# Transformer layer: latent attention, convolution branch, expert-choice MoE, final norm

A Trainium2 kernel in raw Bass, and a series of changes to it. Each change is traced through the code, then its result is given.

The kernel runs one layer over 512 sample and 128 prompt tokens, with one instruction stream per engine and semaphores as the only order between streams. After attention, convolution and output projection, `residual` and `norm` treat five token tiles in the order `[4, 0, 1, 2, 3]`: `x` is stored to `acc_d`, and the normalised tile, double-buffered in `xn2`, is stored to `hn_d` under one semaphore per store. The router's affinities give each of 16 experts 80 token rows (`idxc`) and their weights (`gates`). For each expert `pool` gathers rows of `hn_d` into `xg`, `pe` transposes them and runs the gate, up and down matmuls from six weight slots that `sp` refills, and the scalar and vector engines apply the activation, the modulation and the gates. `pool` then accumulates `yw` into `acc_d`, one expert's scatter after another, and a final norm follows.

## The inputs

The reference program's inputs, by name, type and shape:

~~~text
x_prompt: float32 [1, 128, 1024]
x_sample: float32 [1, 512, 1024]
cache_ckv: float32 [1, 1, 256, 256]
cache_krope: float32 [1, 1, 256, 32]
c: float32 [1, 1024]
c_ctx: float32 [1024]
w_mod: float32 [1, 1024, 6144]
b_mod: float32 [1, 6144]
attn_norm_g: float32 [1, 1024]
w_in: float32 [1, 1024, 2080]
q_norm_g: float32 [1, 768]
w_q_up: float32 [1, 768, 768]
kv_norm_g: float32 [1, 256]
w_kv_up: float32 [1, 256, 1024]
conv_w: float32 [1, 31, 512]
conv_b: float32 [1, 512]
conv_ln_g: float32 [1, 512]
conv_ln_b: float32 [1, 512]
w_out: float32 [1, 1024, 1024]
ffn_norm_g: float32 [1, 1024]
w_router: float32 [1, 1024, 16]
w_gate: float32 [1, 16, 1024, 1024]
w_up: float32 [1, 16, 1024, 1024]
w_down: float32 [1, 16, 1024, 1024]
final_norm_g: float32 [1024]
~~~

## The kernel

This version passes the check below. Parts that the changes do not touch are left out, as marked.

~~~python
from contextlib import ExitStack
import concourse.bass as bass
from concourse import mybir
F32 = mybir.dt.float32
U32 = mybir.dt.uint32
ALU = mybir.AluOpType
ACT = mybir.ActivationFunctionType
AX = mybir.AxisListType.X
P = 128
D = 1024
KD = D // P
NS, NP = 512, 128
NT = NS + NP
TT = NT // P
CTX = 256
NK = CTX + NT
KS = CTX + NS
H, DN, DR, DV = 8, 64, 32, 64
DQK = DN + DR
QR, KR, CC, W = 768, 256, 512, 31
QC, KC, CT = QR // P, KR // P, CC // P
GRID = 64
E, F = 16, 1024
CS, CP = 2 * NS // E, 2 * NP // E
C = CS + CP
EPS = 1e-6
PAD = (W - 1) // 2
GW = PAD + NS + PAD + NP + PAD
CW = NS + PAD + NP
CP0 = NS + PAD
V_C, V_CCTX, V_AG, V_FG, V_QG, V_KG, V_CB, V_LG, V_LB, V_BM = 0, 8, 16, 24, 32, 38, 40, 44, 48, 52
VR = V_BM + 48
NMOD = 6
HALF = 12
SLOT = 4 * F
SLOTS = 6
def layer(nc, x_prompt, x_sample, cache_ckv, cache_krope, c, c_ctx, w_mod, b_mod, attn_norm_g, w_in,
# ... lines 38 to 40 left out
    with ctx:
        def sb(name, n, dt=F32):
            return ctx.enter_context(nc.sbuf_tensor(name, [P, n], dt))
        def sem(name):
            return ctx.enter_context(nc.semaphore(name))
# ... lines 46 to 48 left out
        V = ring[:, 4608:4608 + 7 * 512].rearrange("p (t n) -> p t n", t=7)
# ... lines 50 to 57 left out
        QT = xr[:, :].rearrange("p (h n) -> p h n", h=H)
# ... lines 59 to 66 left out
        PT = hr[:, 0:1536].rearrange("p (b n) -> p b n", b=2)
        On = hr[:, 1536:4096].rearrange("p (t n) -> p t n", t=TT)
        xn2 = hr[:, 0:2048].rearrange("p (b n) -> p b n", b=2)
        gtmp = hr[:, 2048:3072].rearrange("p (b n) -> p b n", b=2)
        h2T = hr[:, 3072:5120].rearrange("p (b k n) -> p b k n", b=2, k=KD)
# ... lines 72 to 95 left out
        cact = sb("cond_silu", 16)[:, :].rearrange("p (g k) -> p g k", g=2)
        modc = sb("modulation", 96)[:, :].rearrange("p (m g) -> p m g", g=2)
        A1 = sb("scale1", 16)[:, :].rearrange("p (k g) -> p k g", g=2)
        A2 = sb("scale2", 16)[:, :].rearrange("p (k g) -> p k g", g=2)
        ss = sb("sum_squares", 8)
        rs = sb("rstd", 8)
        rq = sb("rstd_q", 8)
        mx = sb("row_max", 2)
        nb = sb("exp_bias", 2)
        psm = sb("exp_sum", 2)
        rin = sb("exp_sum_inv", 2)
        wr = sb("w_router", KD * E)[:, :].rearrange("p (k n) -> p k n", k=KD)
        aff = sb("affinity", 2 * E)[:, :].rearrange("p (b n) -> p b n", b=2)
        affn = sb("affinity_n", 2 * E)[:, :].rearrange("p (b n) -> p b n", b=2)
        sm = sb("router_stats", 8)
        idxf = sb("choice_f", E)
        idxc = sb("choice", E, U32)
        gates = sb("gates", E)
        xg = wkr[:, 0:D]
        yw = wkr[:, D:2 * D]
        xsT = gvr[:, 0:KD * C].rearrange("p (k n) -> p k n", k=KD)
        eh = gvr[:, 640:640 + KD * C].rearrange("p (k n) -> p k n", k=KD)
        esil = gvr[:, 1280:1280 + KD * C].rearrange("p (k n) -> p k n", k=KD)
        A2f = gvr[:, 1920:1920 + KD * C].rearrange("p (k n) -> p k n", k=KD)
        S2f = ckr[:, 0:KD * C].rearrange("p (k n) -> p k n", k=KD)
        G2f = ckr[:, 640:640 + KD * C].rearrange("p (k n) -> p k n", k=KD)
        yT = wikr[:, 0:KD * C].rearrange("p (k n) -> p k n", k=KD)
        xmod = wikr[:, 640:640 + KD * C].rearrange("p (k n) -> p k n", k=KD)
        fgb = wikr[:, 1280:1280 + D]
        affT = kr[0:E, 0:NT]
        topv = ckr[0:E, 1280:1280 + C]
        topi = ckr[0:E, 1360:1360 + C].bitcast(U32)
        topf = ckr[0:E, 1440:1440 + C]
        diag = ckr[:, 1520:1520 + 256].rearrange("p (b n) -> p b n", b=2)
        ost = wikr[:, 1536:1536 + 288]
        ps = ctx.enter_context(nc.psum_tensor("ps", [P, 8 * 512], F32))
        def bank(b, lo=0, hi=512, p=P, p0=0):
            return ps[p0:p, b * 512 + lo:b * 512 + hi]
        acc_d = nc.dram_tensor("residual", [NT, D], F32, kind="Internal").ap()
        hn_d = nc.dram_tensor("normed", [NT, D], F32, kind="Internal").ap()
        names = """ld_small ld_cache ld_x0 ld_x1 ld_x2 ld_x3 ld_x4 ld_glu ld_winq ld_winkv ld_wkv ld_wq ld_wout
        ld_router ld_fg vecT_ps vecT_sb cact_ok sqx rstdx_s rstdx xn_ok mod_ps mod1 mod2 a1_ok hT_ps hTa hTd
        tr_ctx ctx_sb glu_pad glu_mul conv_ops conv_done pj ev sq_ok qst kvs kvs_r kvr ckv_ok rotk krt kT_rope
        rk_step wq_ok rotq rq_step rope_a ln_mean ln_d ln_sq ln_var ln_s ln_r ln_n ln_out qs_s qs_r qu_done
        nk_ps nk_sb out_kv diag_ok g1_ps g1_sb s_ps smax nb_ok exp_ok t_ps pta ptd pv_ps rin_ok o_ok at_ps ata atd
        op_ps g1m x1_ok x1sq x1s x1r x1n out_x1 out_hn0 out_hn1 out_hn2 out_hn3 out_hn4 xt_ps h2a h2d lg_ps lmax lexp lrec affn_ok aff_ps affT_ok
        topk sel sel_ps sel_sb full_ok sm_free a2_ok
        gath xt2_ps xm1 xs_ok a_ps u_ps sil h_ok y_ps yT_ok yt_ps yw_ok scat
        ld_acc0 ld_acc1 ld_acc2 ld_acc3 ld_acc4 fsq fsr frec fin_ok out_y gcol_ok""".split()
        s = {n: sem(n) for n in names}
        wmod_ld = [sem(f"wmod_ld{j}") for j in range(4)]
        slot_ld = [sem(f"slot_ld{j}") for j in range(SLOTS)]
        block = ctx.enter_context(nc.Block())
        wmod_v = w_mod[0].rearrange("(k p) n -> p k n", p=P)
        win_v = w_in[0].rearrange("(k p) n -> p k n", p=P)
        wm_buf = [wm_a, wm_c, wm_h, wm_a] + [[wm_c, wm_x, wm_a][j % 3] for j in range(8)]
        wm_sem = [0, 1, 2, 0] + [[1, 3, 0][j % 3] for j in range(8)]
        wm_cnt = [16 * (wm_sem[:j + 1].count(wm_sem[j])) for j in range(HALF)]
        wm_prev = [max([i for i in range(j) if wm_sem[i] == wm_sem[j]], default=None) for j in range(HALF)]
        def rope_units(u):
            return 4 * (u // 5) + min(u % 5, 4)
        @block.sync
        def _(sp):
            def load_mod(j):
                if wm_prev[j] is not None:
                    sp.wait_ge(s["mod_ps"], wm_prev[j] + 1)
                sp.dma_start(wm_buf[j], wmod_v[:, :, 512 * j:512 * j + 512]).then_inc(wmod_ld[wm_sem[j]], 16)
            def load_heads(dst, src, chunks, a, b, done):
                for k in range(chunks):
                    rows = src[0, k * P:(k + 1) * P, :].rearrange("p (h f) -> p h f", h=H)
                    for lo, w, col in ((0, a, 0), (a, b, H * a)):
                        sp.dma_start(dst[:, k, col:col + H * w].rearrange("p (h f) -> p h f", h=H),
                                     rows[:, :, lo:lo + w]).then_inc(done, 16)
# ... lines 169 to 192 left out
            def slots(e, wait):
                for n in range(SLOTS):
                    w = [w_gate, w_gate, w_up, w_up, w_down, w_down][n]
                    wait(n)
                    dst = ring[:, n * SLOT:(n + 1) * SLOT].rearrange("p (k n) -> p k n", k=4)
                    src = w[0, e].rearrange("(k p) n -> p k n", p=P) if isinstance(e, int) else \
                        w[0, bass.ds(e, 1)].rearrange("o (k p) n -> p (o k) n", p=P)
                    sp.dma_start(dst, src[:, 4 * (n % 2):4 * (n % 2) + 4, :]).then_inc(slot_ld[n], 16)
            def wait_first(n):
                if n == 0:
                    sp.wait_ge(s["pv_ps"], H * TT)
                if n == 4:
                    sp.wait_ge(s["op_ps"], TT)
            slots(0, wait_first)
            with sp.Fori(1, E) as e:
                slots(e, lambda n: sp.wait_ge(s[["a_ps", "u_ps", "y_ps"][n // 2]], e))
            sp.wait_ge(s["scat"], 16 * E)
            for t in range(TT):
                sp.dma_start(x[:, t, :], acc_d[t * P:(t + 1) * P, :]).then_inc(s[f"ld_acc{t}"], 16)
            for t in range(TT):
                sp.wait_ge(s["fin_ok"], t + 1)
# ... lines 214 to 218 left out
        def _(pe):
# ... lines 220 to 258 left out
            def q_stat(i):
                pe.wait_ge(s["sq_ok"], i + 1)
                if i == 0:
                    pe.wait_ge(s["ctx_sb"], 1)
                for t in range(TT):
                    last = mm(bank(4, t, t + 1), sq[:, i % 3, t * P:(t + 1) * P], ones[:, 0:1],
                              start=(i == 0 and t == 0), stop=(i == QC - 1), skip_group_check=True)
                last.then_inc(s["qst"], 1)
            for i in range(17):
# ... lines 268 to 275 left out
                for lo, hi, b in ((0, NS, 2 * (i % 2)), (NS, NT, 2 * (i % 2) + 1)):
                    for k in range(KD):
# ... lines 278 to 282 left out
                        else:
                            M = P if i < 16 else DR
# ... lines 285 to 358 left out
            def scores(u):
                h, t = divmod(u, TT)
                if u >= 2:
                    pe.wait_ge(s["exp_ok"], u - 1)
                b = 2 * (u % 2)
                q = QT[0:DQK, h, t * P:(t + 1) * P]
                if t < 4:
                    mm(bank(b), q, kT[0:DQK, h, 0:512], start=True, stop=True)
                    mm(bank(b + 1, 0, KS - 512), q, kT[0:DQK, h, 512:KS], start=True, stop=True).then_inc(s["s_ps"], 1)
                else:
                    mm(bank(b, 0, NP), q, kT[0:DQK, h, KS:NK], start=True, stop=True).then_inc(s["s_ps"], 1)
# ... lines 370 to 405 left out
            def out_proj(i):
                t = order[i]
                if i >= 2:
                    pe.wait_ge(s["g1m"], 2 * (i - 1))
                for n in range(2):
                    for k in [4, 5, 6, 7, 0, 1, 2, 3]:
                        o = CP0 if t == 4 else t * P
                        m = mixA[:, k, t * P:(t + 1) * P] if k < 4 else mixC[:, k - 4, o:o + P]
                        last = mm(bank(2 * (i % 2) + n), m, wout[:, k, n * 512:(n + 1) * 512],
                                  start=(k == 4), stop=(k == 3))
                last.then_inc(s["op_ps"], 1)
            def x_to_features(i):
                pe.wait_ge(s["x1n"], i + 1)
                if i >= 1:
                    pe.wait_ge(s["h2a"], 4 * i)
                    pe.wait_ge(s["h2d"], 4 * i)
                for k in range(KD):
                    last = tr(bank(4 + k // 4, (k % 4) * P, (k % 4 + 1) * P), xn2[:, i % 2, k * P:(k + 1) * P], ident)
                last.then_inc(s["xt_ps"], 1)
            def router(i):
                pe.wait_ge(s["h2a"], 4 * (i + 1))
                pe.wait_ge(s["h2d"], 4 * (i + 1))
                if i >= 1:
                    pe.wait_ge(s["lexp"], i)
                for k in range(KD):
                    last = mm(bank(6, 0, E), h2T[:, i % 2, k, :], wr[:, k, :], start=(k == 0), stop=(k == KD - 1))
                last.then_inc(s["lg_ps"], 1)
            def aff_transpose(i):
                pe.wait_ge(s["affn_ok"], i + 1)
                if i >= 1:
                    pe.wait_ge(s["affT_ok"], i)
                tr(bank(7, 0, P, E), affn[:, i % 2, :], ident).then_inc(s["aff_ps"], 1)
            pe.wait_ge(s["ata"], 2)
            pe.wait_ge(s["atd"], 2)
# ... lines 440 to 458 left out
            tr(bank(5, E, 2 * E, C), topv, ident[0:E, 0:E]).then_inc(s["sel_ps"], 1)
            pe.wait_ge(s["sel_sb"], 2)
            with pe.Fori(0, E) as e:
                pe.wait_ge(s["gath"], e * 16 + 16)
                for k in range(KD):
                    last = tr(bank(6 + k // 4, (k % 4) * C, (k % 4 + 1) * C), xg[0:C, k * P:(k + 1) * P],
                              ident[0:C, 0:C])
                last.then_inc(s["xt2_ps"], 1)
                pe.wait_ge(s["xs_ok"], e + 1)
                for m, (b0, done) in enumerate(((0, s["a_ps"]), (2, s["u_ps"]), (4, s["y_ps"]))):
                    if m == 2:
                        pe.wait_ge(s["h_ok"], e + 1)
                    pe.wait_ge(slot_ld[2 * m], e * 16 + 16)
                    pe.wait_ge(slot_ld[2 * m + 1], e * 16 + 16)
# ... lines 473 to 478 left out
                    last.then_inc(done, 1)
                pe.wait_ge(s["yT_ok"], e + 1)
                for k in range(KD):
                    last = tr(bank(6 + k // 4, (k % 4) * P, (k % 4 + 1) * P, C), yT[:, k, :], ident)
                last.then_inc(s["yt_ps"], 1)
                pe.wait_ge(s["yw_ok"], e + 1)
        @block.scalar
        def _(act):
            A = nc.scalar.activation
# ... lines 488 to 504 left out
            act.wait_ge(s["gcol_ok"], 1)
            A(rs[:, 0:TT], ss[:, 0:TT], ACT.Sqrt, scale=1.0 / D, bias=ss[:, 5:6]).then_inc(s["rstdx_s"], 1)
            act.wait_ge(s["a1_ok"], 1)
            for k in range(0, KD, 2):
# ... lines 509 to 512 left out
            for i in range(17):
# ... lines 514 to 521 left out
                elif i < 8:
# ... lines 523 to 525 left out
                    A(gluv[:, cc, PAD:PAD + NS], bank(b), ACT.Copy)
                    A(gluv[:, cc, 2 * PAD + NS:2 * PAD + NT], bank(b + 1, 0, NP), ACT.Copy).then_inc(s["ev"], 1)
                elif i < 14:
                    A(qlat[:, i - 8, 0:NS], bank(b), ACT.Copy)
                    A(qlat[:, i - 8, NS:NT], bank(b + 1, 0, NP), ACT.Copy).then_inc(s["ev"], 1)
                elif i < 16:
                    A(ckvT[:, i - 14, CTX:KS], bank(b), ACT.Copy)
                    A(ckvT[:, i - 14, KS:NK], bank(b + 1, 0, NP), ACT.Copy).then_inc(s["ev"], 1)
                else:
                    A(kr[0:DR, CTX:KS], bank(b, 0, 512, DR), ACT.Copy)
                    A(kr[0:DR, KS:NK], bank(b + 1, 0, NP, DR), ACT.Copy).then_inc(s["ev"], 1)
            act.wait_ge(s["qst"], QC)
            A(rq[:, 0:TT], bank(4, 0, TT), ACT.Sqrt, scale=1.0 / QR, bias=ss[:, 5:6]).then_inc(s["qs_s"], 1)
            act.wait_ge(s["kvs"], 1)
            A(sq[:, 2, 0:NS], bank(5), ACT.Sqrt, scale=1.0 / KR, bias=ss[:, 5:6]).then_inc(s["kvs_r"], 1)
            A(sq[:, 2, NS:NT], bank(6, 0, NP), ACT.Sqrt, scale=1.0 / KR, bias=ss[:, 5:6]).then_inc(s["kvs_r"], 1)
            for i in range(6):
                b = 2 * ((17 + i) % 2)
# ... lines 544 to 554 left out
            for i in range(4):
                b = 2 * ((23 + i) % 2)
                act.wait_ge(s["pj"], 24 + i)
                for a in range(2):
                    A(kT[0:DN, 2 * i + a, 0:512], bank(b, 0, 512, DN * (a + 1), DN * a), ACT.Copy)
                    last = A(kT[0:DN, 2 * i + a, 512:NK], bank(b + 1, 0, NK - 512, DN * (a + 1), DN * a), ACT.Copy)
                last.then_inc(s["ev"], 1)
            act.wait_ge(s["ln_var"], 1)
            A(rv[:, 0:NS], bank(5), ACT.Sqrt, scale=1.0 / CC, bias=ss[:, 5:6]).then_inc(s["ln_s"], 1)
            A(rv[:, NS:CW], bank(6, 0, CW - NS), ACT.Sqrt, scale=1.0 / CC, bias=ss[:, 5:6]).then_inc(s["ln_s"], 1)
            for r in range(2):
                act.wait_ge(s["rq_step"], 3 * (r + 1))
                for j in range(4):
                    A(QT[DN:DQK, 4 * r + j, :], qr[DR * j:DR * (j + 1), r, :], ACT.Copy).then_inc(s["rope_a"], 1)
            for t in range(7):
                act.wait_ge(s["pj"], 28 + t)
                A(V[:, t, :], bank(2 * ((27 + t) % 2)), ACT.Copy).then_inc(s["ev"], 1)
            for k in range(CT):
                act.wait_ge(s["ln_n"], k + 1)
                for lo, hi in ((0, NS), (CP0, CW)):
                    A(mixC[:, k, lo:hi], mixC[:, k, lo:hi], ACT.Silu, scale=vec[:, V_LG + k:V_LG + k + 1],
                      bias=vec[:, V_LB + k:V_LB + k + 1]).then_inc(s["ln_out"], 1)
            for n in range(4):
                b = [5, 6, 4, 7][n]
                act.wait_ge(s["g1_ps"], 4 * (n + 1))
                A(g1b[:, n // 2, (n % 2) * 512:(n % 2 + 1) * 512], bank(b), ACT.Copy).then_inc(s["g1_sb"], 1)
            def exps(u):
                h, t = divmod(u, TT)
                n = KS if t < 4 else NP
                act.wait_ge(s["nb_ok"], u + 1)
                if u >= 2:
                    act.wait_ge(s["t_ps"], u - 1)
                    act.wait_ge(s["rin_ok"], u - 1)
                b = 2 * (u % 2)
                A(Pb[:, u % 2, 0:n], bank(b, 0, n), ACT.Exp, scale=rq[:, t:t + 1], bias=nb[:, u % 2:u % 2 + 1],
                  accum_out=psm[:, u % 2:u % 2 + 1]).then_inc(s["exp_ok"], 1)
            exps(0)
            for u in range(H * TT):
                if u + 1 < H * TT:
                    exps(u + 1)
                act.wait_ge(s["t_ps"], u + 1)
                if u >= 2:
                    act.wait_ge(s["pv_ps"], u - 1)
                n = 512 if u % TT < 4 else NP
                A(PT[:, u % 2, 0:n], bank(4, 0, n), ACT.Copy).then_inc(s["pta"], 1)
            for k in (0, 2):
                act.wait_ge(s["at_ps"], k + 1)
                A(mixA[:, k, 0:NS], bank(0), ACT.Copy)
                A(mixA[:, k, NS:NT], bank(1, 0, NP), ACT.Copy).then_inc(s["ata"], 1)
            order = [4, 0, 1, 2, 3]
            def norm(i):
                t = order[i]
                act.wait_ge(s["x1_ok"], 2 * (i + 1))
                A(g1b_junk, x[:, t, :], ACT.Square, accum_out=ss[:, t:t + 1]).then_inc(s["x1sq"], 1)
                act.wait_ge(s["x1sq"], i + 1)
                A(rs[:, t:t + 1], ss[:, t:t + 1], ACT.Sqrt, scale=1.0 / D, bias=ss[:, 5:6]).then_inc(s["x1s"], 1)
                act.dma_start(acc_d[t * P:(t + 1) * P, :], x[:, t, :]).then_inc(s["out_x1"], 16)
                act.wait_ge(s["x1n"], i + 1)
                act.dma_start(hn_d[t * P:(t + 1) * P, :], xn2[:, i % 2, :]).then_inc(s[f"out_hn{i}"], 16)
            def h2(i):
                g = 1 if order[i] == 4 else 0
                act.wait_ge(s["xt_ps"], i + 1)
                if i >= 2:
                    act.wait_ge(s["lg_ps"], i - 1)
                for k in range(4):
                    A(h2T[:, i % 2, k, :], bank(4, k * P, (k + 1) * P), ACT.Identity, scale=A2[:, k, g:g + 1],
                      bias=modc[:, 24 + k, g:g + 1]).then_inc(s["h2a"], 1)
            def rexp(i):
                act.wait_ge(s["lmax"], i + 1)
                if i >= 2:
                    act.wait_ge(s["affn_ok"], i - 1)
                A(aff[:, i % 2, :], bank(6, 0, E), ACT.Exp, bias=sm[:, i % 2:i % 2 + 1],
                  accum_out=sm[:, 2 + i % 2:3 + i % 2]).then_inc(s["lexp"], 1)
            g1b_junk = qlr[:, 2 * D:2 * D + D]
            for i in range(TT):
                norm(i)
                if i >= 1:
                    h2(i - 1)
                if i >= 2:
                    rexp(i - 2)
            rexp(3)
            h2(4)
            rexp(4)
            act.wait_ge(s["sel_sb"], 2)
            with act.Fori(0, E) as e:
                act.wait_ge(s["a_ps"], e + 1)
                act.wait_ge(s["h_ok"], e)
                A(esil.rearrange("p (b f) n -> p b (f n)", b=2), ps[:, 0:1024].rearrange("p (b n) -> p b n", b=2)[:, :, 0:4 * C],
                  ACT.Silu).then_inc(s["sil"], 1)
                act.wait_ge(s["yt_ps"], e + 1)
                act.wait_ge(s["scat"], e * 16)
                A(yw[0:C, :], ps[0:C, 6 * 512:8 * 512], ACT.Copy, scale=gates[0:C, bass.ds(e, 1)]).then_inc(s["yw_ok"], 1)
            for t in range(TT):
                act.wait_ge(s[f"ld_acc{t}"], 16)
                A(g1b_junk, x[:, t, :], ACT.Square, accum_out=ss[:, t:t + 1]).then_inc(s["fsq"], 1)
                act.wait_ge(s["fsq"], t + 1)
                A(rs[:, t:t + 1], ss[:, t:t + 1], ACT.Sqrt, scale=1.0 / D, bias=ss[:, 5:6]).then_inc(s["fsr"], 1)
        @block.vector
        def _(dve):
            v = nc.vector
            v.memset(ss[:, 5:6], EPS).then_inc(s["gcol_ok"], 1)
            dve.wait_ge(s["vecT_ps"], 1)
            v.tensor_copy(vec[:, :], bank(7, 128, 128 + VR)).then_inc(s["vecT_sb"], 1)
            v.tensor_copy(cw, bank(6, 256, 256 + CT * W).rearrange("p (c w) -> p c w", c=CT)).then_inc(s["vecT_sb"], 1)
            dve.wait_ge(s["tr_ctx"], 1)
            v.tensor_copy(kr[0:DR, 0:CTX], bank(4, 0, CTX, DR)).then_inc(s["ctx_sb"], 1)
            v.tensor_copy(ckvT[:, :, 0:CTX], bank(5).rearrange("p (k n) -> p k n", k=KC)).then_inc(s["ctx_sb"], 1)
            dve.wait_ge(s["rstdx_s"], 1)
            v.reciprocal(rs[:, 0:TT], rs[:, 0:TT]).then_inc(s["rstdx"], 1)
            dve.wait_ge(s["rstdx"], 1)
            for t in range(TT):
                v.tensor_scalar(x[:, t, :], x[:, t, :], rs[:, t:t + 1], None, ALU.mult).then_inc(s["xn_ok"], 1)
            dve.wait_ge(s["mod_ps"], 4)
            v.tensor_tensor(modc[:, 0:16, :], bank(7, 0, 32).rearrange("p (m g) -> p m g", g=2),
# ... lines 669 to 700 left out
            dve.wait_ge(s["qs_r"], 1)
            v.tensor_scalar(rq[:, 0:TT], rq[:, 0:TT], float(DQK) ** -0.5, None, ALU.mult).then_inc(s["qs_r"], 1)
            dve.wait_ge(s["kvs_r"], 2)
            v.reciprocal(sq[:, 2, :], sq[:, 2, :]).then_inc(s["kvr"], 1)
# ... lines 705 to 744 left out
            def maxima(u):
                t = u % TT
                n = KS if t < 4 else NP
                dve.wait_ge(s["s_ps"], u + 1)
                if u >= 2:
                    dve.wait_ge(s["exp_ok"], u - 1)
                v.reduce_max(mx[:, u % 2:u % 2 + 1], bank(2 * (u % 2), 0, n), AX).then_inc(s["smax"], 1)
                dve.wait_ge(s["smax"], u + 1)
                v.tensor_scalar(nb[:, u % 2:u % 2 + 1], mx[:, u % 2:u % 2 + 1], rq[:, t:t + 1], -1.0,
                                ALU.mult, ALU.mult).then_inc(s["nb_ok"], 1)
            def output(u):
                h, t = divmod(u, TT)
                dve.wait_ge(s["pv_ps"], u + 1)
                dve.wait_ge(s["rin_ok"], u + 1)
                v.tensor_scalar(On[:, t, h * DV:(h + 1) * DV], bank(6 + u % 2, 0, DV), rin[:, u % 2:u % 2 + 1], None,
                                ALU.mult).then_inc(s["o_ok"], 1)
            dve.wait_ge(s["qs_r"], 2)
# ... lines 762 to 783 left out
            def residual(i):
                t = order[i]
                g = 1 if t == 4 else 0
                dve.wait_ge(s["op_ps"], i + 1)
                dve.wait_ge(s[f"ld_x{t}"], 32)
                for n in range(2):
                    c = slice(n * 512, (n + 1) * 512)
                    if i >= 1:
                        dve.wait_ge(s["x1_ok"], 2 * i)
                    v.tensor_tensor(gtmp[:, n, :], bank(2 * (i % 2) + n), g1b[:, g, c], ALU.mult).then_inc(s["g1m"], 1)
                for n in range(2):
                    c = slice(n * 512, (n + 1) * 512)
                    dve.wait_ge(s["g1m"], 2 * i + n + 1)
                    v.tensor_tensor(x[:, t, c], x[:, t, c], gtmp[:, n, :], ALU.add).then_inc(s["x1_ok"], 1)
                dve.wait_ge(s["x1s"], i + 1)
                v.reciprocal(rs[:, t:t + 1], rs[:, t:t + 1]).then_inc(s["x1r"], 1)
                dve.wait_ge(s["x1r"], i + 1)
                if i >= 2:
                    dve.wait_ge(s["xt_ps"], i - 1)
                    dve.wait_ge(s[f"out_hn{i - 2}"], 16)
                dve.wait_ge(s["x1_ok"], 2 * (i + 1))
                v.tensor_scalar(xn2[:, i % 2, :], x[:, t, :], rs[:, t:t + 1], None, ALU.mult).then_inc(s["x1n"], 1)
            def h2(i):
                g = 1 if order[i] == 4 else 0
                dve.wait_ge(s["xt_ps"], i + 1)
                if i >= 2:
                    dve.wait_ge(s["lg_ps"], i - 1)
                for k in range(4, KD):
                    v.tensor_scalar(h2T[:, i % 2, k, :], bank(5, (k - 4) * P, (k - 3) * P), A2[:, k, g:g + 1],
                                    modc[:, 24 + k, g:g + 1], ALU.mult, ALU.add).then_inc(s["h2d"], 1)
            def softmax_in(i):
                dve.wait_ge(s["lg_ps"], i + 1)
                if i >= 2:
                    dve.wait_ge(s["lexp"], i - 1)
                v.tensor_reduce(sm[:, i % 2:i % 2 + 1], bank(6, 0, E), AX, ALU.max, negate=True).then_inc(s["lmax"], 1)
            def softmax_out(i):
                dve.wait_ge(s["lexp"], i + 1)
                v.reciprocal(sm[:, 4 + i % 2:5 + i % 2], sm[:, 2 + i % 2:3 + i % 2]).then_inc(s["lrec"], 1)
                dve.wait_ge(s["lrec"], i + 1)
                if i >= 2:
                    dve.wait_ge(s["aff_ps"], i - 1)
                v.tensor_scalar(affn[:, i % 2, :], aff[:, i % 2, :], sm[:, 4 + i % 2:5 + i % 2], None,
                                ALU.mult).then_inc(s["affn_ok"], 1)
            def aff_out(i):
                t = order[i]
                dve.wait_ge(s["aff_ps"], i + 1)
                v.tensor_copy(affT[:, t * P:(t + 1) * P], bank(7, 0, P, E)).then_inc(s["affT_ok"], 1)
            top = [0]
            def choose(src, o, rounds):
                for r in range(rounds):
                    best = topv[:, o + 8 * r:o + 8 * r + 8]
                    v.max(best, src).then_inc(s["topk"], 1)
                    dve.wait_ge(s["topk"], top[0] + 1)
                    v.max_index(topi[:, o + 8 * r:o + 8 * r + 8], best, src).then_inc(s["topk"], 1)
                    dve.wait_ge(s["topk"], top[0] + 2)
                    v.match_replace(src, best, src, -1.0).then_inc(s["topk"], 1)
                    dve.wait_ge(s["topk"], top[0] + 3)
                    top[0] += 3
            dve.wait_ge(s["a2_ok"], 1)
            for i in range(TT):
# ... lines 844 to 851 left out
                if i == 3:
                    dve.wait_ge(s["affT_ok"], 1)
                    choose(affT[:, NS:NT], CS, CP // 8)
            softmax_in(3)
# ... lines 856 to 861 left out
            aff_out(4)
            dve.wait_ge(s["affT_ok"], TT)
            choose(affT[:, 0:NS], 0, CS // 8)
            v.tensor_copy(topf[:, 0:CS], topi[:, 0:CS]).then_inc(s["sel"], 1)
            v.tensor_scalar(topf[:, CS:C], topi[:, CS:C], float(NS), None, ALU.add).then_inc(s["sel"], 1)
            dve.wait_ge(s["sel_ps"], 1)
            v.tensor_copy(idxc[0:C, :], bank(5, 0, E, C)).then_inc(s["sel_sb"], 1)
            v.tensor_copy(gates[0:C, :], bank(5, E, 2 * E, C)).then_inc(s["sel_sb"], 1)
            def two(b):
                return ps[:, b * 512:(b + 2) * 512].rearrange("p (b n) -> p b n", b=2)[:, :, 0:4 * C]
            def half(t):
                return t.rearrange("p (b f) n -> p b (f n)", b=2)
            dve.wait_ge(s["full_ok"], 6)
            with dve.Fori(0, E) as e:
                dve.wait_ge(s["xt2_ps"], e + 1)
                v.tensor_tensor(half(xmod), two(6), half(A2f), ALU.mult).then_inc(s["xm1"], 1)
                dve.wait_ge(s["xm1"], e + 1)
                v.tensor_tensor(xsT, xmod, S2f, ALU.add).then_inc(s["xs_ok"], 1)
                dve.wait_ge(s["sil"], e + 1)
                dve.wait_ge(s["u_ps"], e + 1)
                v.tensor_tensor(half(eh), two(2), half(esil), ALU.mult).then_inc(s["h_ok"], 1)
                dve.wait_ge(s["y_ps"], e + 1)
                v.tensor_tensor(half(yT), two(4), half(G2f), ALU.mult).then_inc(s["yT_ok"], 1)
            dve.wait_ge(s["ld_fg"], 16)
            for t in range(TT):
# ... lines 887 to 892 left out
        def _(pool):
            g_ = nc.gpsimd
            for o, n in ((0, PAD), (PAD + NS, PAD), (2 * PAD + NT, PAD)):
                last = g_.memset(gluv[:, :, o:o + n], 0.0)
            last.then_inc(s["glu_pad"], 1)
            for cc in range(CT):
                pool.wait_ge(s["ev"], 2 * cc + 2)
                g_.tensor_tensor(gluv[:, cc, PAD:PAD + NS], gluv[:, cc, PAD:PAD + NS], sq[:, cc % 2, 0:NS], ALU.mult)
                o = 2 * PAD + NS
                g_.tensor_tensor(gluv[:, cc, o:o + NP], gluv[:, cc, o:o + NP], sq[:, cc % 2, NS:NT],
                                 ALU.mult).then_inc(s["glu_mul"], 1)
            pool.wait_ge(s["glu_mul"], CT)
            for i in range(QC + KC):
                pool.wait_ge(s["ev"], 9 + i)
                if 3 <= i < QC:
                    pool.wait_ge(s["qst"], i - 2)
                if i >= QC:
                    pool.wait_ge(s["qst"], QC)
                src = qlat[:, i, :] if i < QC else ckvT[:, i - QC, CTX:NK]
                g_.tensor_tensor(sq[:, i % 3, :], src, src, ALU.mult).then_inc(s["sq_ok"], 1)
                if i == 2:
                    pool.wait_ge(s["ld_wq"], 32 * QC)
                    for k in range(QC):
                        last = g_.tensor_scalar(wq[:, k, :], wq[:, k, :], vec[:, V_QG + k:V_QG + k + 1], None,
                                                ALU.mult)
                    last.then_inc(s["wq_ok"], 1)
            for k in range(CT):
                pool.wait_ge(s["ln_d"], k + 1)
                g_.tensor_tensor(dsq[:, k, :], mixC[:, k, :], mixC[:, k, :], ALU.mult).then_inc(s["ln_sq"], 1)
            pool.wait_ge(s["nk_sb"], 1)
            pool.dma_start(new_ckv[0, 0], ost[:, 0:KR]).then_inc(s["out_kv"], 16)
            pool.dma_start(new_krope[0, 0], ost[:, KR:KR + DR]).then_inc(s["out_kv"], 16)
            for n in range(16):
                if n >= 2:
                    pool.wait_ge(s["g1_ps"], n - 1)
                g, k = divmod(n, KD)
                g_.tensor_scalar(diag[:, n % 2, :], ident, modc[:, 16 + k, g:g + 1], None, ALU.mult).then_inc(s["diag_ok"], 1)
            pool.wait_ge(s["at_ps"], 4)
            pool.wait_ge(s["a2_ok"], 1)
            for dst, src in ((A2f, A2), (S2f, modc[:, 24:32, :]), (G2f, modc[:, 40:48, :])):
                for g, lo, hi in ((0, 0, CS), (1, CS, C)):
                    g_.tensor_copy(dst[:, :, lo:hi], src[:, :, g:g + 1].broadcast_to([P, KD, hi - lo])).then_inc(s["full_ok"], 1)
            pool.wait_ge(s["out_kv"], 32)
            pool.dma_start(fgb, final_norm_g.rearrange("(o n) -> o n", o=1).broadcast_to([P, D])).then_inc(s["ld_fg"], 16)
            def scatter(e):
                pool.wait_ge(s["yw_ok"], e + 1)
                if e >= 1:
                    pool.wait_ge(s["scat"], 16 * e)
                g_.indirect_dma_start(acc_d, bass.IndirectOffsetOnAxis(ap=idxc[0:C, e:e + 1], axis=0), yw[0:C, :], None,
                                      compute_op=ALU.add).then_inc(s["scat"], 16)
            pool.wait_ge(s["sel_sb"], 2)
            for i in range(TT):
                pool.wait_ge(s[f"out_hn{i}"], 16)
            pool.wait_ge(s["out_x1"], 16 * TT)
            for e in range(E):
                if e >= 1:
                    pool.wait_ge(s["xt2_ps"], e)
                g_.indirect_dma_start(xg[0:C, :], None, hn_d, bass.IndirectOffsetOnAxis(ap=idxc[0:C, e:e + 1], axis=0)).then_inc(s["gath"], 16)
                if e >= 1:
                    scatter(e - 1)
            scatter(E - 1)
_INS = ["x_prompt", "x_sample", "cache_ckv", "cache_krope", "c", "c_ctx", "w_mod", "b_mod", "attn_norm_g", "w_in",
        "q_norm_g", "w_q_up", "kv_norm_g", "w_kv_up", "conv_w", "conv_b", "conv_ln_g", "conv_ln_b", "w_out",
        "ffn_norm_g", "w_router", "w_gate", "w_up", "w_down", "final_norm_g"]
_OUTS = [(1, 128, 1024), (1, 512, 1024), (1, 1, 128, 256), (1, 1, 128, 32)]
def _tables():
    import numpy as _np
    t = _np.zeros((128, 1408), _np.float32)
    t[:, 0:128] = _np.eye(128)
    t[:, 128:256] = 1.0
    for m in range(128):
        if m % 16 < 8:
            t[m + 8, 256 + m] = -1.0
        else:
            t[m - 8, 256 + m] = 1.0
    inv = (1.0 / (_np.float32(10000.0) ** (_np.arange(0, 16, 2, dtype=_np.float32) / _np.float32(16)))).astype(_np.float32)
    pos = _np.arange(512)
    f = _np.arange(128) % 32
    where = _np.where(f[:, None] < 16, pos[None, :] // 64, pos[None, :] % 64).astype(_np.float32)
    ang = (where * inv[f % 8][:, None]).astype(_np.float32)
    t[:, 384:896] = _np.cos(ang)
    t[:, 896:1408] = _np.sin(ang)
    return t
def kernel(**inputs):
    import numpy as _np
    import concourse.bacc as _bacc
    from concourse import mybir as _mybir
    from concourse.bass_utils import run_bass_kernel_spmd as _run
    nc = _bacc.Bacc("TRN2", target_bir_lowering=False, num_devices=1, dynamic_dma_scratch_size=4096)
    arrays, args = {}, []
    for name in _INS:
        a = _np.ascontiguousarray(inputs[name])
        arrays[f"in_{name}_dram"] = a
        args.append(nc.dram_tensor(f"in_{name}_dram", a.shape, _mybir.dt.from_np(a.dtype), kind="ExternalInput").ap())
    arrays["in_tables_dram"] = _tables()
    args.append(nc.dram_tensor("in_tables_dram", (128, 1408), _mybir.dt.float32, kind="ExternalInput").ap())
    for i, shape in enumerate(_OUTS):
        args.append(nc.dram_tensor(f"out_{i}_dram", shape, _mybir.dt.float32, kind="ExternalOutput").ap())
# ... lines 991 to 994 left out
~~~

## The check

Each version is built for the chip and then run in the instruction-level simulator with its race detector on. The run must end, and the outputs must be finite and agree with the reference within bounds. A version can fail by a data race (a PSUM bank conflict among them), a semaphore race, a deadlock, NaN or inf, wrong values, a read of memory that it has not written, or a refusal by the build. The simulator fills memory that was never written with NaN and refuses most reads of bytes that still belong to an earlier tile.

## Change 1, to the kernel above

~~~diff
--- before.py
+++ after.py
@@ -111,6 +111,9 @@
         idxf = sb("choice_f", E)
         idxc = sb("choice", E, U32)
         gates = sb("gates", E)
+        col_g = sb("gather_rows", 1, U32)
+        col_s = sb("scatter_rows", 1, U32)
+        col_w = sb("row_gates", 1)
         xg = wkr[:, 0:D]
         yw = wkr[:, D:2 * D]
         xsT = gvr[:, 0:KD * C].rearrange("p (k n) -> p k n", k=KD)
@@ -138,9 +141,9 @@
         tr_ctx ctx_sb glu_pad glu_mul conv_ops conv_done pj ev sq_ok qst kvs kvs_r kvr ckv_ok rotk krt kT_rope
         rk_step wq_ok rotq rq_step rope_a ln_mean ln_d ln_sq ln_var ln_s ln_r ln_n ln_out qs_s qs_r qu_done
         nk_ps nk_sb out_kv diag_ok g1_ps g1_sb s_ps smax nb_ok exp_ok t_ps pta ptd pv_ps rin_ok o_ok at_ps ata atd
-        op_ps g1m x1_ok x1sq x1s x1r x1n out_x1 out_hn0 out_hn1 out_hn2 out_hn3 out_hn4 xt_ps h2a h2d lg_ps lmax lexp lrec affn_ok aff_ps affT_ok
+        op_ps g1m x1_ok x1sq x1s x1r x1n out_x1 out_hn xt_ps h2a h2d lg_ps lmax lexp lrec affn_ok aff_ps affT_ok
         topk sel sel_ps sel_sb full_ok sm_free a2_ok
-        gath xt2_ps xm1 xs_ok a_ps u_ps sil h_ok y_ps yT_ok yt_ps yw_ok scat
+        col_ok gath xt2_ps xm1 xs_ok a_ps u_ps sil h_ok y_ps yT_ok yt_ps yw_ok scat
         ld_acc0 ld_acc1 ld_acc2 ld_acc3 ld_acc4 fsq fsr frec fin_ok out_y gcol_ok""".split()
         s = {n: sem(n) for n in names}
         wmod_ld = [sem(f"wmod_ld{j}") for j in range(4)]
@@ -610,7 +613,7 @@
                 A(rs[:, t:t + 1], ss[:, t:t + 1], ACT.Sqrt, scale=1.0 / D, bias=ss[:, 5:6]).then_inc(s["x1s"], 1)
                 act.dma_start(acc_d[t * P:(t + 1) * P, :], x[:, t, :]).then_inc(s["out_x1"], 16)
                 act.wait_ge(s["x1n"], i + 1)
-                act.dma_start(hn_d[t * P:(t + 1) * P, :], xn2[:, i % 2, :]).then_inc(s[f"out_hn{i}"], 16)
+                act.dma_start(hn_d[t * P:(t + 1) * P, :], xn2[:, i % 2, :]).then_inc(s["out_hn"], 16)
             def h2(i):
                 g = 1 if order[i] == 4 else 0
                 act.wait_ge(s["xt_ps"], i + 1)
@@ -635,15 +638,15 @@
             rexp(3)
             h2(4)
             rexp(4)
-            act.wait_ge(s["sel_sb"], 2)
             with act.Fori(0, E) as e:
                 act.wait_ge(s["a_ps"], e + 1)
                 act.wait_ge(s["h_ok"], e)
                 A(esil.rearrange("p (b f) n -> p b (f n)", b=2), ps[:, 0:1024].rearrange("p (b n) -> p b n", b=2)[:, :, 0:4 * C],
                   ACT.Silu).then_inc(s["sil"], 1)
                 act.wait_ge(s["yt_ps"], e + 1)
+                act.wait_ge(s["gath"], e * 16 + 16)
                 act.wait_ge(s["scat"], e * 16)
-                A(yw[0:C, :], ps[0:C, 6 * 512:8 * 512], ACT.Copy, scale=gates[0:C, bass.ds(e, 1)]).then_inc(s["yw_ok"], 1)
+                A(yw[0:C, :], ps[0:C, 6 * 512:8 * 512], ACT.Copy, scale=col_w[0:C, 0:1]).then_inc(s["yw_ok"], 1)
             for t in range(TT):
                 act.wait_ge(s[f"ld_acc{t}"], 16)
                 A(g1b_junk, x[:, t, :], ACT.Square, accum_out=ss[:, t:t + 1]).then_inc(s["fsq"], 1)
@@ -800,7 +803,7 @@
                 dve.wait_ge(s["x1r"], i + 1)
                 if i >= 2:
                     dve.wait_ge(s["xt_ps"], i - 1)
-                    dve.wait_ge(s[f"out_hn{i - 2}"], 16)
+                    dve.wait_ge(s["out_hn"], 16 * (i - 1))
                 dve.wait_ge(s["x1_ok"], 2 * (i + 1))
                 v.tensor_scalar(xn2[:, i % 2, :], x[:, t, :], rs[:, t:t + 1], None, ALU.mult).then_inc(s["x1n"], 1)
             def h2(i):
@@ -934,23 +937,24 @@
                     g_.tensor_copy(dst[:, :, lo:hi], src[:, :, g:g + 1].broadcast_to([P, KD, hi - lo])).then_inc(s["full_ok"], 1)
             pool.wait_ge(s["out_kv"], 32)
             pool.dma_start(fgb, final_norm_g.rearrange("(o n) -> o n", o=1).broadcast_to([P, D])).then_inc(s["ld_fg"], 16)
-            def scatter(e):
+            pool.wait_ge(s["sel_sb"], 2)
+            pool.wait_ge(s["out_hn"], 16 * TT)
+            pool.wait_ge(s["out_x1"], 16 * TT)
+            with pool.Fori(0, E) as e:
+                pool.wait_ge(s["xt2_ps"], e)
+                pool.wait_ge(s["yw_ok"], e)
+                pool.wait_ge(s["sel_sb"], 2)
+                g_.tensor_copy(col_g[0:C, :], idxc[0:C, bass.ds(e, 1)])
+                g_.tensor_copy(col_w[0:C, :], gates[0:C, bass.ds(e, 1)]).then_inc(s["col_ok"], 1)
+                pool.wait_ge(s["col_ok"], e + 1)
+                pool.wait_ge(s["out_hn"], 16 * TT)
+                g_.indirect_dma_start(xg[0:C, :], None, hn_d, bass.IndirectOffsetOnAxis(ap=col_g[0:C, 0:1], axis=0)).then_inc(s["gath"], 16)
                 pool.wait_ge(s["yw_ok"], e + 1)
-                if e >= 1:
-                    pool.wait_ge(s["scat"], 16 * e)
-                g_.indirect_dma_start(acc_d, bass.IndirectOffsetOnAxis(ap=idxc[0:C, e:e + 1], axis=0), yw[0:C, :], None,
+                pool.wait_ge(s["scat"], e * 16)
+                pool.wait_ge(s["out_x1"], 16 * TT)
+                g_.indirect_dma_start(acc_d, bass.IndirectOffsetOnAxis(ap=col_g[0:C, 0:1], axis=0), yw[0:C, :], None,
                                       compute_op=ALU.add).then_inc(s["scat"], 16)
-            pool.wait_ge(s["sel_sb"], 2)
-            for i in range(TT):
-                pool.wait_ge(s[f"out_hn{i}"], 16)
-            pool.wait_ge(s["out_x1"], 16 * TT)
-            for e in range(E):
-                if e >= 1:
-                    pool.wait_ge(s["xt2_ps"], e)
-                g_.indirect_dma_start(xg[0:C, :], None, hn_d, bass.IndirectOffsetOnAxis(ap=idxc[0:C, e:e + 1], axis=0)).then_inc(s["gath"], 16)
-                if e >= 1:
-                    scatter(e - 1)
-            scatter(E - 1)
+                pool.wait_ge(s["scat"], e * 16 + 16)
 _INS = ["x_prompt", "x_sample", "cache_ckv", "cache_krope", "c", "c_ctx", "w_mod", "b_mod", "attn_norm_g", "w_in",
         "q_norm_g", "w_q_up", "kv_norm_g", "w_kv_up", "conv_w", "conv_b", "conv_ln_g", "conv_ln_b", "w_out",
         "ffn_norm_g", "w_router", "w_gate", "w_up", "w_down", "final_norm_g"]
~~~

The gather and scatter loop on `pool` becomes a `Fori` that copies each expert's rows and gates into `col_g` and `col_w`, and the five `out_hn` semaphores become one. Two things are to be checked: whether `out_hn` at `16 * (i - 1)` proves that the store from the `xn2` half being overwritten has landed, and whether `col_g` and `col_w` keep expert `e`'s values until their last reader finishes.

`act` issues one store into `hn_d` per `norm(i)`, from `xn2[:, i % 2, :]`, and each adds 16 to `out_hn`. In `residual(2)` the vector engine is about to overwrite half 0, which store 0 reads, and waits for `16 * (i - 1)`, which is 16. Before that, it waited for `x1s` at 3. That third increment stands in `norm(2)`, behind store 1 in `act`'s program, so both stores have been issued. The Trainium skill's page "DMA: Bandwidth & Descriptors" says that a 128-partition transfer runs on 16 engines, each adding 1 as its share lands. Eight engines done with both stores make 16 while the other eight are still on store 0. The count does not prove store 0: a semaphore race.

`pool` rewrites `col_g` and `col_w` in pass `e` after `yw_ok` reached `e`, so `act` has read `col_w`, and after the previous pass ended on `scat` at `16 * e`, so the scatter has used `col_g`. The columns hold; the shared `out_hn` does not.

Verdict: it fails with a semaphore race.

Result: the version failed with a semaphore race.

~~~text
SemaphoreRace: DVE (I-3884) waits for semaphore $189 out_hn >= 16, which can be met by Activation (I-2852) (incremented it to 16) and also by Activation (I-2859) (incremented it to 32): on hardware the wait may pass after either.
~~~

## Change 2, to the kernel above

~~~diff
--- before.py
+++ after.py
@@ -111,6 +111,7 @@
         idxf = sb("choice_f", E)
         idxc = sb("choice", E, U32)
         gates = sb("gates", E)
+        flag = sb("flag", 1)
         xg = wkr[:, 0:D]
         yw = wkr[:, D:2 * D]
         xsT = gvr[:, 0:KD * C].rearrange("p (k n) -> p k n", k=KD)
@@ -140,7 +141,7 @@
         nk_ps nk_sb out_kv diag_ok g1_ps g1_sb s_ps smax nb_ok exp_ok t_ps pta ptd pv_ps rin_ok o_ok at_ps ata atd
         op_ps g1m x1_ok x1sq x1s x1r x1n out_x1 out_hn0 out_hn1 out_hn2 out_hn3 out_hn4 xt_ps h2a h2d lg_ps lmax lexp lrec affn_ok aff_ps affT_ok
         topk sel sel_ps sel_sb full_ok sm_free a2_ok
-        gath xt2_ps xm1 xs_ok a_ps u_ps sil h_ok y_ps yT_ok yt_ps yw_ok scat
+        gath xt2_ps xm1 xs_ok a_ps u_ps sil h_ok y_ps yT_ok yt_ps yw_ok yw_free scat
         ld_acc0 ld_acc1 ld_acc2 ld_acc3 ld_acc4 fsq fsr frec fin_ok out_y gcol_ok""".split()
         s = {n: sem(n) for n in names}
         wmod_ld = [sem(f"wmod_ld{j}") for j in range(4)]
@@ -638,11 +639,10 @@
             act.wait_ge(s["sel_sb"], 2)
             with act.Fori(0, E) as e:
                 act.wait_ge(s["a_ps"], e + 1)
-                act.wait_ge(s["h_ok"], e)
                 A(esil.rearrange("p (b f) n -> p b (f n)", b=2), ps[:, 0:1024].rearrange("p (b n) -> p b n", b=2)[:, :, 0:4 * C],
                   ACT.Silu).then_inc(s["sil"], 1)
                 act.wait_ge(s["yt_ps"], e + 1)
-                act.wait_ge(s["scat"], e * 16)
+                act.wait_ge(s["yw_free"], e + 1)
                 A(yw[0:C, :], ps[0:C, 6 * 512:8 * 512], ACT.Copy, scale=gates[0:C, bass.ds(e, 1)]).then_inc(s["yw_ok"], 1)
             for t in range(TT):
                 act.wait_ge(s[f"ld_acc{t}"], 16)
@@ -944,6 +944,7 @@
             for i in range(TT):
                 pool.wait_ge(s[f"out_hn{i}"], 16)
             pool.wait_ge(s["out_x1"], 16 * TT)
+            g_.memset(flag[:, :], 0.0).then_inc(s["yw_free"], 1)
             for e in range(E):
                 if e >= 1:
                     pool.wait_ge(s["xt2_ps"], e)
~~~

The scalar engine's expert loop drops its wait on `h_ok` and replaces its wait on `scat` by one on a new semaphore, `yw_free`, which a `memset` of `flag` on `pool` increments. Two things are to be checked: whether every write of `esil` still follows the vector engine's read of the previous expert's `esil`, and whether `yw_free` reaches `e + 1` for every `e` of the loop.

`act` writes `esil` for expert `e` after `a_ps` reaches `e + 1`. The vector engine's `tensor_tensor` that reads `esil` increments `h_ok`. `pe` passed `pe.wait_ge(s["h_ok"], e + 1)` in its pass `e - 1`, where it asked for `e`, before it issued the matmuls that bring `a_ps` to `e + 1`. The wait on `a_ps` therefore implies the earlier read, and `esil` is safe.

`yw_free` is incremented by one instruction, the `memset` in front of `for e in range(E):`, which runs once. Pass 0 of `act` needs 1, goes through and brings `yw_ok` to 1. Pass 1 needs 2, and `act` stops before its copy into `yw`.

With `yw_ok` at 1, `pe` stops at the end of its pass 1, where it needs 2. `pool` issues gather 2 and stops in `scatter(1)`, also needing 2. The vector engine waits for `xt2_ps` at 3 and `sp` for `a_ps` at 3, both owed by `pe`. None of `pool`'s remaining instructions adds to `yw_free`, so the streams are deadlocked.

Verdict: it deadlocks.

Result: the version deadlocked.

~~~text
DeadlockException: Deadlock detected!
simulate(): machine quiescent with 7 timeline(s) still parked — deadlock:
  The program has branches, so an instruction said to be still to come may never run.
  Core 0: ACT is stuck at I-4362 (FusedRegOps, just before kernel.py:646): yw_free (Sem223) is 1 and must be >= 2. Everything found on this core that adds to it has run; PL I-4199 (Memset, kernel.py:947) is the last in program order.
  Core 0: PE is stuck at I-2361 (RegisterAlu, just after kernel.py:483): yw_ok (Sem222) is 1 and must be >= 2. ACT I-2938 (Activation, kernel.py:646) adds 1 on each pass of its loop, and ACT is stuck in that loop at I-4362.
[cut]
~~~

## Change 3, to the kernel above

~~~diff
--- before.py
+++ after.py
@@ -111,6 +111,7 @@
         idxf = sb("choice_f", E)
         idxc = sb("choice", E, U32)
         gates = sb("gates", E)
+        flag = sb("flag", 1)
         xg = wkr[:, 0:D]
         yw = wkr[:, D:2 * D]
         xsT = gvr[:, 0:KD * C].rearrange("p (k n) -> p k n", k=KD)
@@ -140,7 +141,7 @@
         nk_ps nk_sb out_kv diag_ok g1_ps g1_sb s_ps smax nb_ok exp_ok t_ps pta ptd pv_ps rin_ok o_ok at_ps ata atd
         op_ps g1m x1_ok x1sq x1s x1r x1n out_x1 out_hn0 out_hn1 out_hn2 out_hn3 out_hn4 xt_ps h2a h2d lg_ps lmax lexp lrec affn_ok aff_ps affT_ok
         topk sel sel_ps sel_sb full_ok sm_free a2_ok
-        gath xt2_ps xm1 xs_ok a_ps u_ps sil h_ok y_ps yT_ok yt_ps yw_ok scat
+        gath xt2_ps xm1 xs_ok a_ps u_ps sil h_ok y_ps yT_ok yt_ps yw_ok yw_free scat
         ld_acc0 ld_acc1 ld_acc2 ld_acc3 ld_acc4 fsq fsr frec fin_ok out_y gcol_ok""".split()
         s = {n: sem(n) for n in names}
         wmod_ld = [sem(f"wmod_ld{j}") for j in range(4)]
@@ -638,7 +639,6 @@
             act.wait_ge(s["sel_sb"], 2)
             with act.Fori(0, E) as e:
                 act.wait_ge(s["a_ps"], e + 1)
-                act.wait_ge(s["h_ok"], e)
                 A(esil.rearrange("p (b f) n -> p b (f n)", b=2), ps[:, 0:1024].rearrange("p (b n) -> p b n", b=2)[:, :, 0:4 * C],
                   ACT.Silu).then_inc(s["sil"], 1)
                 act.wait_ge(s["yt_ps"], e + 1)
@@ -936,14 +936,15 @@
             pool.dma_start(fgb, final_norm_g.rearrange("(o n) -> o n", o=1).broadcast_to([P, D])).then_inc(s["ld_fg"], 16)
             def scatter(e):
                 pool.wait_ge(s["yw_ok"], e + 1)
-                if e >= 1:
-                    pool.wait_ge(s["scat"], 16 * e)
                 g_.indirect_dma_start(acc_d, bass.IndirectOffsetOnAxis(ap=idxc[0:C, e:e + 1], axis=0), yw[0:C, :], None,
                                       compute_op=ALU.add).then_inc(s["scat"], 16)
+                pool.wait_ge(s["scat"], 16 * (e + 1))
+                g_.memset(flag[:, :], 0.0).then_inc(s["yw_free"], 1)
             pool.wait_ge(s["sel_sb"], 2)
             for i in range(TT):
                 pool.wait_ge(s[f"out_hn{i}"], 16)
             pool.wait_ge(s["out_x1"], 16 * TT)
+            g_.memset(flag[:, :], 0.0).then_inc(s["yw_free"], 1)
             for e in range(E):
                 if e >= 1:
                     pool.wait_ge(s["xt2_ps"], e)
~~~

The scalar engine's wait on `h_ok` is removed, and `scatter` now waits on `scat` after its own DMA and then increments a new semaphore, `yw_free`, through a `memset` of `flag`. Two things are to be checked: whether every write of `esil` still follows the vector engine's read of the previous expert's `esil`, and whether each accumulate into `acc_d` lands before the next one starts.

`act` writes `esil` after `a_ps` at `e + 1`. `pe` reaches those matmuls only after its pass `e - 1` waited for `h_ok` at `e`, and `h_ok` is incremented by the instruction that reads `esil`. That order holds. `scatter(e)` issues its DMA and then waits for `scat` at `16 * (e + 1)`; with one scatter in flight, the full count means that it has landed before the next is issued. That holds too.

There remains `flag`. `pool` writes it by a `memset` before the loop and again at the end of `scatter(0)`. The waits between them are on `xt2_ps`, `yw_ok` and `scat`. The first `memset` reports its completion only through `yw_free`, and the diff adds no wait on `yw_free`; `act` still waits on `scat`. Program order on `pool` is not completion, so the two writes are unordered: a data race. A chip would not be harmed: by the Trainium skill's page "GPSIMD Engine Reference" each core finishes its own partitions' share before the next instruction, and both writes store 0.0.

Verdict: it fails with a data race.

Result: the version failed with a data race.

~~~text
RaceCondition: Single-core race (core 0)
WRITE(flag) without proper synchronization with prior op WRITE(flag) which is Pool instruction #60, but this WRITE is only synchronized with Pool instructions through #58.
Prior Instruction I-4201 :  PL Memset wait:S[out_x1]>=80 out=[dt.float32@flag_set:[[1, 128], [1, 1]]] mode=Const constant=0  update:S[yw_free]++1
Current Instruction I-4214 :  PL Memset wait:S[scat]>=16 out=[dt.float32@flag_set:[[1, 128], [1, 1]]] mode=Const constant=0  update:S[yw_free]++1
~~~

## Change 4, to the kernel above

~~~diff
--- before.py
+++ after.py
@@ -111,6 +111,7 @@
         idxf = sb("choice_f", E)
         idxc = sb("choice", E, U32)
         gates = sb("gates", E)
+        flag = sb("flag", 1)
         xg = wkr[:, 0:D]
         yw = wkr[:, D:2 * D]
         xsT = gvr[:, 0:KD * C].rearrange("p (k n) -> p k n", k=KD)
@@ -138,7 +139,7 @@
         tr_ctx ctx_sb glu_pad glu_mul conv_ops conv_done pj ev sq_ok qst kvs kvs_r kvr ckv_ok rotk krt kT_rope
         rk_step wq_ok rotq rq_step rope_a ln_mean ln_d ln_sq ln_var ln_s ln_r ln_n ln_out qs_s qs_r qu_done
         nk_ps nk_sb out_kv diag_ok g1_ps g1_sb s_ps smax nb_ok exp_ok t_ps pta ptd pv_ps rin_ok o_ok at_ps ata atd
-        op_ps g1m x1_ok x1sq x1s x1r x1n out_x1 out_hn0 out_hn1 out_hn2 out_hn3 out_hn4 xt_ps h2a h2d lg_ps lmax lexp lrec affn_ok aff_ps affT_ok
+        op_ps g1m x1_ok x1sq x1s x1r x1n out_x1 out_hn xt_ps h2a h2d lg_ps lmax lexp lrec affn_ok aff_ps affT_ok
         topk sel sel_ps sel_sb full_ok sm_free a2_ok
         gath xt2_ps xm1 xs_ok a_ps u_ps sil h_ok y_ps yT_ok yt_ps yw_ok scat
         ld_acc0 ld_acc1 ld_acc2 ld_acc3 ld_acc4 fsq fsr frec fin_ok out_y gcol_ok""".split()
@@ -610,7 +611,7 @@
                 A(rs[:, t:t + 1], ss[:, t:t + 1], ACT.Sqrt, scale=1.0 / D, bias=ss[:, 5:6]).then_inc(s["x1s"], 1)
                 act.dma_start(acc_d[t * P:(t + 1) * P, :], x[:, t, :]).then_inc(s["out_x1"], 16)
                 act.wait_ge(s["x1n"], i + 1)
-                act.dma_start(hn_d[t * P:(t + 1) * P, :], xn2[:, i % 2, :]).then_inc(s[f"out_hn{i}"], 16)
+                act.dma_start(hn_d[t * P:(t + 1) * P, :], xn2[:, i % 2, :]).then_inc(s["out_hn"], 16)
             def h2(i):
                 g = 1 if order[i] == 4 else 0
                 act.wait_ge(s["xt_ps"], i + 1)
@@ -800,7 +801,7 @@
                 dve.wait_ge(s["x1r"], i + 1)
                 if i >= 2:
                     dve.wait_ge(s["xt_ps"], i - 1)
-                    dve.wait_ge(s[f"out_hn{i - 2}"], 16)
+                    dve.wait_ge(s["out_hn"], 16 * (i - 1))
                 dve.wait_ge(s["x1_ok"], 2 * (i + 1))
                 v.tensor_scalar(xn2[:, i % 2, :], x[:, t, :], rs[:, t:t + 1], None, ALU.mult).then_inc(s["x1n"], 1)
             def h2(i):
@@ -941,8 +942,7 @@
                 g_.indirect_dma_start(acc_d, bass.IndirectOffsetOnAxis(ap=idxc[0:C, e:e + 1], axis=0), yw[0:C, :], None,
                                       compute_op=ALU.add).then_inc(s["scat"], 16)
             pool.wait_ge(s["sel_sb"], 2)
-            for i in range(TT):
-                pool.wait_ge(s[f"out_hn{i}"], 16)
+            pool.wait_ge(s["out_hn"], 16 * TT)
             pool.wait_ge(s["out_x1"], 16 * TT)
             for e in range(E):
                 if e >= 1:
~~~

The five semaphores `out_hn0` to `out_hn4`, one for each store into `hn_d`, are replaced by a single `out_hn` on which the vector engine and `pool` wait for cumulative counts. Two things are to be checked: whether `out_hn` at `16 * (i - 1)` proves that the store from `xn2[:, i % 2, :]` has landed, and whether `16 * TT` proves that all of `hn_d` is written before the first gather.

The stores into `hn_d` alternate between the halves of `xn2`: store 0 reads half 0, store 1 half 1, and `residual(2)` writes half 0 again. Its guard is `dve.wait_ge(s["out_hn"], 16 * (i - 1))`, a count of 16. Earlier in `residual(2)` the vector engine waited for `x1s` at 3, which `act` gives in `norm(2)`, after issuing store 1 in `norm(1)`. Two stores of 16 increments each can thus be in flight on one semaphore.

The Trainium skill's page "DMA: Bandwidth & Descriptors" has each of the 16 engines add 1 on its own completion, with no order across engines. Eight engines through both stores give 8 x 2 = 16, while the other eight have not finished store 0. The vector engine may then overwrite half 0 under store 0, and rows of tile 4 in `hn_d` would receive tile 1's values.

On `pool`, five stores add 80 in all and `16 * TT` is 80, so that wait needs every increment and does prove `hn_d` complete. The wait in `residual` remains a semaphore race.

Verdict: it fails with a semaphore race.

Result: the version failed with a semaphore race.

~~~text
SemaphoreRace: DVE (I-3886) waits for semaphore $189 out_hn >= 16, which can be met by Activation (I-2852) (incremented it to 16) and also by Activation (I-2859) (incremented it to 32): on hardware the wait may pass after either.
~~~

## Change 5, to the kernel above

~~~diff
--- before.py
+++ after.py
@@ -111,6 +111,7 @@
         idxf = sb("choice_f", E)
         idxc = sb("choice", E, U32)
         gates = sb("gates", E)
+        flag = sb("flag", 1)
         xg = wkr[:, 0:D]
         yw = wkr[:, D:2 * D]
         xsT = gvr[:, 0:KD * C].rearrange("p (k n) -> p k n", k=KD)
@@ -140,7 +141,7 @@
         nk_ps nk_sb out_kv diag_ok g1_ps g1_sb s_ps smax nb_ok exp_ok t_ps pta ptd pv_ps rin_ok o_ok at_ps ata atd
         op_ps g1m x1_ok x1sq x1s x1r x1n out_x1 out_hn0 out_hn1 out_hn2 out_hn3 out_hn4 xt_ps h2a h2d lg_ps lmax lexp lrec affn_ok aff_ps affT_ok
         topk sel sel_ps sel_sb full_ok sm_free a2_ok
-        gath xt2_ps xm1 xs_ok a_ps u_ps sil h_ok y_ps yT_ok yt_ps yw_ok scat
+        gath xt2_ps xm1 xs_ok a_ps u_ps sil h_ok y_ps yT_ok yt_ps yw_ok yw_free scat
         ld_acc0 ld_acc1 ld_acc2 ld_acc3 ld_acc4 fsq fsr frec fin_ok out_y gcol_ok""".split()
         s = {n: sem(n) for n in names}
         wmod_ld = [sem(f"wmod_ld{j}") for j in range(4)]
@@ -642,7 +643,7 @@
                 A(esil.rearrange("p (b f) n -> p b (f n)", b=2), ps[:, 0:1024].rearrange("p (b n) -> p b n", b=2)[:, :, 0:4 * C],
                   ACT.Silu).then_inc(s["sil"], 1)
                 act.wait_ge(s["yt_ps"], e + 1)
-                act.wait_ge(s["scat"], e * 16)
+                act.wait_ge(s["yw_free"], e + 1)
                 A(yw[0:C, :], ps[0:C, 6 * 512:8 * 512], ACT.Copy, scale=gates[0:C, bass.ds(e, 1)]).then_inc(s["yw_ok"], 1)
             for t in range(TT):
                 act.wait_ge(s[f"ld_acc{t}"], 16)
@@ -936,14 +937,15 @@
             pool.dma_start(fgb, final_norm_g.rearrange("(o n) -> o n", o=1).broadcast_to([P, D])).then_inc(s["ld_fg"], 16)
             def scatter(e):
                 pool.wait_ge(s["yw_ok"], e + 1)
-                if e >= 1:
-                    pool.wait_ge(s["scat"], 16 * e)
                 g_.indirect_dma_start(acc_d, bass.IndirectOffsetOnAxis(ap=idxc[0:C, e:e + 1], axis=0), yw[0:C, :], None,
                                       compute_op=ALU.add).then_inc(s["scat"], 16)
+                pool.wait_ge(s["scat"], 16 * (e + 1))
+                g_.memset(flag[:, :], 0.0).then_inc(s["yw_free"], 1)
             pool.wait_ge(s["sel_sb"], 2)
             for i in range(TT):
                 pool.wait_ge(s[f"out_hn{i}"], 16)
             pool.wait_ge(s["out_x1"], 16 * TT)
+            g_.memset(flag[:, :], 0.0).then_inc(s["yw_free"], 1)
             for e in range(E):
                 if e >= 1:
                     pool.wait_ge(s["xt2_ps"], e)
~~~

The scalar engine's wait on `scat` before it writes `yw` becomes a wait on a new semaphore, `yw_free`, which `pool` increments by a `memset` of `flag` once before its loop and once after each scatter lands. Two things are to be checked: whether `yw_free` reaches `e + 1` only after the scatter of expert `e - 1` has read `yw`, and whether successive accumulates into `acc_d` never overlap.

The `memset` before `pool`'s loop brings `yw_free` to 1, and each `scatter(e)` adds 1 after `scat` reached `16 * (e + 1)`. In pass 0 `act` needs 1, and `pool` gives it before gather 0. In pass `e` it needs `e + 1`: the first increment plus those of `scatter(0)` to `scatter(e - 1)`. The last of these follows `scat` at `16 * e`, so the scatter of expert `e - 1` has read `yw`. There are 17 increments and the highest wait is 16. The writes of `flag` are in order as well: `scatter(e)` passes `yw_ok` at `e + 1`, which `act` gives only after seeing all `e + 1` earlier `memset` completions.

For `acc_d`, `scatter(e)` waits for its own 16 increments before it returns, and the next accumulate is issued after that on the same stream. With one scatter in flight, no other DMA can fill its count, so no two read-modify-writes overlap. Gather `e` precedes `scatter(e - 1)` in `pool`'s program, so `pe` has its next rows; `scatter(e - 1)` waits for `yw_ok` at `e` and for its own DMA, which need nothing beyond pass `e - 1`, so no circle of waits forms.

Verdict: it passes the check.

Result: the version passed the check.
